# A change to a kernel

A Trainium2 kernel in raw Bass. Each change is traced through the code before it is run; then its result is given, and at the end why.

## The inputs

From the reference program:

~~~python
D_MODEL = 1024
BATCH = 1
SEQ = 512
DEPTH = 1
DEC_BATCH = 1
DEC_SEQ = 32
PAST_LEN = 256
CHUNK = 64
Q_BLOCK = 128
HEAD_DIM = 64
N_HEADS_A = 8
N_HEADS_B = 8
WIDTH_A = N_HEADS_A * HEAD_DIM
WIDTH_B = N_HEADS_B * HEAD_DIM
IDX_HEADS = 8
IDX_DIM = 64
TOPK_MAX = 256
ROPE_THETA = 500000.0
EPS = 1e-6
NEG_INF = -1e30
D_IN = 4 * WIDTH_A + IDX_HEADS * IDX_DIM + IDX_DIM + IDX_HEADS + 4 * WIDTH_B + 2 * D_MODEL
kernel_name = "dsa_stickbreaking_gated_hybrid_step"
_drawn_inputs = setup_inputs
def setup_inputs(seed: int = 0) -> dict:
    key = jax.random.key(seed)
    ks = jax.random.split(key, 16)
    nrm = lambda k, shape, scale: jax.random.normal(k, shape, jnp.float32) * scale
    return {
        "x_prompt": nrm(ks[0], (BATCH, SEQ, D_MODEL), 1.0),
        "x_sample": nrm(ks[1], (DEC_BATCH, DEC_SEQ, D_MODEL), 1.0),
        "cache_a_k": nrm(ks[2], (DEPTH, DEC_BATCH, PAST_LEN, N_HEADS_A, HEAD_DIM), 1.0),
        "cache_a_v": nrm(ks[3], (DEPTH, DEC_BATCH, PAST_LEN, N_HEADS_A, HEAD_DIM), 1.0),
        "cache_idx_k": nrm(ks[4], (DEPTH, DEC_BATCH, PAST_LEN, IDX_DIM), 1.0),
        "cache_b_k": nrm(ks[5], (DEPTH, DEC_BATCH, PAST_LEN, N_HEADS_B, HEAD_DIM), 1.0),
        "cache_b_v": nrm(ks[6], (DEPTH, DEC_BATCH, PAST_LEN, N_HEADS_B, HEAD_DIM), 1.0),
        "norm_g": 1.0 + nrm(ks[7], (DEPTH, D_MODEL), 0.02),
        "w_in": nrm(ks[8], (DEPTH, D_MODEL, D_IN), D_MODEL ** -0.5),
        "q_norm_g": 1.0 + nrm(ks[9], (DEPTH, HEAD_DIM), 0.02),
        "k_norm_g": 1.0 + nrm(ks[10], (DEPTH, HEAD_DIM), 0.02),
        "idx_k_norm_g": 1.0 + nrm(ks[11], (DEPTH, IDX_DIM), 0.02),
        "w_a_out": nrm(ks[12], (DEPTH, WIDTH_A, D_MODEL), WIDTH_A ** -0.5),
        "w_b_out": nrm(ks[13], (DEPTH, WIDTH_B, D_MODEL), WIDTH_B ** -0.5),
        "w_o": nrm(ks[14], (DEPTH, D_MODEL, D_MODEL), D_MODEL ** -0.5),
    }
def setup_inputs(seed=0):
    import zlib
    import numpy as np
    out = dict(_drawn_inputs(seed))
    spreads = {}
    factors = {'cache_b_k': 3.033, 'norm_g': 2.844, 'q_norm_g': 8.0, 'idx_k_norm_g': 2.759}
    for name, (base, spread) in spreads.items():
        noise = np.random.default_rng([zlib.crc32(name.encode()), seed]).standard_normal(out[name].shape)
        drawn = base * np.exp(spread * noise) if base else spread * noise
        out[name] = __import__('jax').numpy.asarray(drawn.astype(out[name].dtype))
    for name, factor in factors.items():
        out[name] = (out[name] * factor).astype(out[name].dtype)
    return out
~~~

## The kernel

This version passes the check below. Parts that the changes do not touch are left out, as marked.

~~~python
from contextlib import ExitStack
import numpy as np
import concourse.bass as bass
from concourse import mybir
F32 = mybir.dt.float32
F32R = mybir.dt.float32r
BF16 = mybir.dt.bfloat16
ALU = mybir.AluOpType
ACT = mybir.ActivationFunctionType
AX = mybir.AxisListType
P = 128
D = 1024
KC = D // P
SEQ, DEC, PAST = 512, 32, 256
NT = SEQ + DEC
HALF_NT = NT // 2
H, HD = 8, 64
PAIRS = H // 2
W = H * HD
EC = W // P
CHUNK = 64
TOPK_P = min(256, SEQ // 4)
TOPK_S = min(256, (PAST + DEC) // 4)
SKEYS = PAST + DEC
KEYS = SEQ + SKEYS
EPS = 1e-6
NEG = -1e30
TAKEN = -3e38
ROT = HD // 4
HR = ROT // 2
UC = 256
TILES = [(0, P), (P, P), (2 * P, P), (3 * P, P), (SEQ, DEC)]
QA, KA, VA, UA, QI = (W * i for i in range(5))
KI = QI + W
WI = KI + HD
QB = WI + H
KB, VB, UB = QB + W, QB + 2 * W, QB + 3 * W
GA = QB + 4 * W
GB = GA + D
KW = HD + H
FIRST = KW + W
FIRST_AT = NT + 1
CHUNK_COLS = FIRST_AT + FIRST
QOFF = {3: 0, 2: 512, 0: 896, 1: 1024}
PACK = 1280
KIND = {"vb": "tm", "ka": "tm", "qa": "tm", "va": "tm", "kb": "fm", "qb": "fm", "ub": "fm", "ua": "fm"}
COL = {"vb": VB, "kb": KB, "qb": QB, "ka": KA, "qa": QA, "va": VA, "ua": UA, "ub": UB}
UNITS = [(n, KIND[n[:2]]) for n in ("vb0", "vb1", "ka0", "ka1", "kb0", "kb1", "qb0", "qb1", "ub0", "qa0", "qa1", "ub1",
                                    "ua0", "ua1", "va0", "va1")]
N_PROJ = len(UNITS)
EARLY_GATES = 2
UNITS += [(f"gate{d}", "gate") for d in range(EARLY_GATES)]
GROUPED = len(UNITS)
# ... lines 54 to 59 left out
U = {name: i for i, (name, _) in enumerate(UNITS)}
GROUPS = []
FIRST_GROUP, LAST_GROUP = {}, {}
for _u in range(GROUPED):
# ... lines 64 to 66 left out
    else:
        GROUPS += [(_u, (f, h)) for f in range(UC // P) for h in range(2)]
    LAST_GROUP[_u] = len(GROUPS) - 1
def groups_of(*names):
    return [g for n in names for g in range(FIRST_GROUP[U[n]], LAST_GROUP[U[n]] + 1)]
STEPS = [(p, blocks) for p in range(PAIRS) for blocks in ((3,), (2,), (1, 0))]
N_STEPS = len(STEPS) + 1
BLOCK_COL = {3: 0, 2: 0, 1: 0, 0: 256}
DOT_FILL = groups_of("vb1")[4:] + groups_of("ka0")
DOTS_PER_FILL = 4
PRE_B = groups_of("ka1", "kb0", "kb1", "qb0")
B_SLOTS = 2 * (N_STEPS + 2)
B_FILL = groups_of("qb1", "ub0", "qa0", "qa1", "ub1", "ua0", "ua1")[:B_SLOTS]
POST_B = groups_of("va0")
A_FILL = groups_of("va1", "gate0", "gate1")
U_GROUPS = groups_of("ub0", "ub1", "ua0", "ua1")
assert DOT_FILL + PRE_B + B_FILL + POST_B + A_FILL == list(range(FIRST_GROUP[U["vb1"]] + 4, len(GROUPS)))
K_SQUARE, K_SCALE = 5, 12
Q_SQUARE, Q_ROTATE = 16, 22
def b_fill(t):
    return B_FILL[2 * t:2 * t + 2]
def a_fill(t):
    return A_FILL[t:t + 1]
def step_blocks(t):
    return STEPS[t][1] if t < len(STEPS) else ("s",)
def step_width(t):
    return SKEYS if t == len(STEPS) else sum(P * (i + 1) for i in step_blocks(t))
def turned_cols(t):
    return 128 * (step_blocks(t)[0] + 1) if step_blocks(t)[0] != 1 else 384
def turned_at(blocks, i, j):
    return P * j if len(blocks) == 1 else {(0, 0): 0, (1, 0): P, (1, 1): 2 * P}[(i, j)]
BANK = []
for _g in range(len(GROUPS)):
    if _g in DOT_FILL:
        BANK.append((6, 7, 4, 5)[DOT_FILL.index(_g) % 4])
    elif _g in PRE_B:
        BANK.append((6, 7, 2, 3)[PRE_B.index(_g) % 4])
    elif _g in B_FILL:
        BANK.append((7, 2, 3)[B_FILL.index(_g) % 3])
    elif _g in POST_B:
        BANK.append((7, 6)[POST_B.index(_g) % 2])
    elif _g in A_FILL:
        BANK.append(7)
    else:
        BANK.append(6 + _g % 2)
ON_ACT = [UNITS[u][0][0] in "vkq" for u, _ in GROUPS]
def outs_by(act, g):
    return sum(1 for k in range(g + 1) if ON_ACT[k] == act)
def bank_before(g):
    for p in range(g - 1, -1, -1):
        if BANK[p] == BANK[g]:
            return p
    return None
def unit_cols(u):
    return 2 * EC * P if UNITS[u][1] == "mix" else KC * UC
def raw_count(u):
    return 16 * (u // 2 + 1)
def sample_units(name):
    return sum(UNITS[v][1] == "tm" for v in range(U[name] + 1))
def big_index(u):
    return sum(kind != "mix" for _, kind in UNITS[:u])
ITEMS = ([("iq", p) for p in range(PAIRS)] + [("ik", 0), ("is", 0)]
         + [("ak", p) for p in range(PAIRS)] + [("ks", 0)]
         + [("aq", p) for p in range(PAIRS)] + [("qs", 0)])
I_ITEMS = range(0, 6)
K_ITEMS = range(6, 11)
Q_ITEMS = range(11, 16)
ITEM_BANK = [n % 6 for n in range(len(ITEMS))]
SCORED = [3, 2, 1, "s"]
SUM_FIRST = 6
DOTS = [(h, b) for b in SCORED[:3] for h in range(H)] + [(0, "s"), (4, "s")]
DOT_BANKS = 4
ROUNDS = {3: TOPK_P // 8, 2: TOPK_P // 8, 1: TOPK_P // 8, "s": TOPK_S // 8}
MIX_BANK = [4, 4, 4, 4, 4, 4, 0, 4]
def n_keys(b):
    return SKEYS if b == "s" else P * (b + 1)
def build(nc, x_kw_qi, cache_a_k, cache_a_v, cache_idx_k, cache_b_k, cache_b_v, q_norm_g, k_norm_g,
          idx_k_norm_g, rope_const, w_units, w_mixes,
          y_fm, new_a_k_p, new_a_v_p, new_idx_k_p, new_b_k_fm, new_b_v_p,
          new_a_k_s, new_a_v_s, new_idx_k_s, new_b_v_s):
    with ExitStack() as ctx:
        place = [(nc.sbuf_base + 63) // 64 * 64]
        def sb_at(name, cols, dt, at):
            return nc.alloc_sbuf_tensor_at(name, [P, cols], dt, offset=at)
        def sb(name, cols, dt=F32):
            at = place[0]
            place[0] += (4 * cols + 31) // 32 * 32
            return sb_at(name, cols, dt, at)
        def sem(name):
            return ctx.enter_context(nc.semaphore(name))
        def by(c, ap):
            return ap.rearrange("p (c n) -> p c n", c=c)
        xhi = by(KC, sb("xhi", KC * NT, F32R)[:, :])
        xlo = by(KC, sb("xlo", KC * NT, F32R)[:, :])
        raw = by(2, sb("raw", 2 * KC * UC)[:, :])
        whi = by(2, sb("whi", 2 * KC * UC, F32R)[:, :])
        wlo = by(2, sb("wlo", 2 * KC * UC, F32R)[:, :])
        at_v = place[0]
        vals = by(7, sb("vals", 7 * W)[:, :])
        at_q = place[0]
        q_flat = sb("q_flat", H * NT)[:, :]
        qP = by(PAIRS, q_flat[:, 0:PAIRS * NT])
        suA = by(PAIRS, q_flat[:, PAIRS * NT:H * NT])
        at_k = place[0]
        kT = by(PAIRS, sb("kT", PAIRS * KEYS)[:, :])
        at_tm = place[0]
        tm = by(5, sb("tm", 5 * D)[:, :])
        at_wk = place[0]
        wk_flat = sb("wk", 5 * PACK)[:, :]
        wk = by(5, wk_flat)
        at_o = place[0]
        oT_flat = sb("oT", 2 * PAIRS * NT)[:, :]
        oT = by(2 * PAIRS, oT_flat)
        bias = sb("bias", PACK)[:, :]
        bias_s = sb("bias_s", SKEYS)[:, :]
        bias_r = sb("bias_r", SKEYS)[:, :]
        low_part = bias_r[:, 0:UC]
        square = sb("square", W)[:, :]
        rot = by(2, sb("rot", 2 * 2 * 9 * ROT)[:, :])
        ident = sb("ident", P)[:, :]
        silu_tmp = sb("silu_tmp", HALF_NT)[:, :]
# ... lines 188 to 206 left out
        rsum = sb("rsum", 8)[:, :]
        assert place[0] <= nc.sbuf_usable_end, (place[0], nc.sbuf_usable_end)
        stages = [by(4, sb_at(f"stage{k}", 4 * CHUNK_COLS, F32, at)[:, :]) for k, at in enumerate((at_tm, at_wk))]
        fhi = by(KC, sb_at("fhi", KC * FIRST, F32R, at_v)[:, :])
        flo = by(KC, sb_at("flo", KC * FIRST, F32R, at_v + 4 * KC * FIRST)[:, :])
        assert at_v + 8 * KC * FIRST <= at_tm and 16 * CHUNK_COLS <= 16 * PACK
        x_square = by(4, oT_flat[:, 0:4 * NT])
# ... lines 214 to 217 left out
        past_i = oT_flat[:, 7 * NT + DEC:7 * NT + DEC + PAST]
        iq_flat = sb_at("iq_flat", H * NT, F32R, at_q)[:, :]
        iqT = by(H, iq_flat[:, 0:H * SEQ])
        iqS = by(H, iq_flat[:, H * SEQ:H * NT])
        iqS4 = by(2, iq_flat[:, H * SEQ:H * NT])
        ikT = by(2, sb_at("ikT", 2 * KEYS, F32R, at_k)[:, :])
        relus = by(4, wk_flat[:, 0:4 * SEQ])
        sig = wk_flat[:, 0:2048].rearrange("p (d r n) -> p d r n", d=2, r=2)
# ... lines 226 to 233 left out
        summed = by(2, wk_flat[:, 2 * NT:4 * NT])
        ohi = by(2 * PAIRS, sb_at("ohi", 2 * PAIRS * NT, F32R, at_tm)[:, :])
        olo = by(2 * PAIRS, sb_at("olo", 2 * PAIRS * NT, F32R, at_o)[:, :])
        mhi = by(KC, sb_at("mhi", KC * NT, F32R, at_v)[:, :])
        mlo = by(KC, sb_at("mlo", KC * NT, F32R, at_q + 4 * PAIRS * NT)[:, :])
        res = by(KC, sb_at("res", KC * NT, F32, at_tm)[:, :])
        assert at_v + 4 * KC * NT <= at_q + 4 * PAIRS * NT and at_q + 4 * PAIRS * NT + 4 * KC * NT <= at_tm
        PS = ctx.enter_context(nc.psum_tensor("PS", [P, 8 * 512], F32))
# ... lines 242 to 246 left out
        const_in, cache_i_in, cache_bk_in, cache_bv_in, cache_ak_in, cache_av_in, res_in = (
            sem(n) for n in ("const_in", "cache_i_in", "cache_bk_in", "cache_bv_in", "cache_ak_in", "cache_av_in",
                             "res_in"))
        w_hi, w_lo, const_ready = (sem(n) for n in ("w_hi", "w_lo", "const_ready"))
        x_sq, x_added, x_ss, x_mean, x_rs = (sem(n) for n in ("x_sq", "x_added", "x_ss", "x_mean", "x_rs"))
        x_hi, x_lo, f_hi, f_lo, x_st = (sem(n) for n in ("x_hi", "x_lo", "f_hi", "f_lo", "x_st"))
        f_hi0, chunk_done, xs_scaled, xn_hi, xn_lo = (
            sem(n) for n in ("f_hi0", "chunk_done", "xs_scaled", "xn_hi", "xn_lo"))
        kw_done, kw_raw_out, qi_done, qi_out, qi_rows = (
            sem(n) for n in ("kw_done", "kw_raw_out", "qi_done", "qi_out", "qi_rows"))
        r_wide_ready, rb_done, rb_out = (sem(n) for n in ("r_wide_ready", "rb_done", "rb_out"))
        sample_rows, group_done, group_act, group_dve = (
            sem(n) for n in ("sample_rows", "group_done", "group_act", "group_dve"))
        kw_tr, kw_out, ki_ss, ki_rs, i_rows = (sem(n) for n in ("kw_tr", "kw_out", "ki_ss", "ki_rs", "i_rows"))
        item_done, item_hi, item_lo, item_out = (sem(n) for n in ("item_done", "item_hi", "item_lo", "item_out"))
        dot_done, relu_done, acc_done = (sem(n) for n in ("dot_done", "relu_done", "acc_done"))
        topk_step, bias_done, bias_rep = (sem(n) for n in ("topk_step", "bias_done", "bias_rep"))
        k_rows, q_rows = sem("k_rows"), sem("q_rows")
        squared, summed_up, rooted, neg_done = (sem(n) for n in ("squared", "summed_up", "rooted", "neg_done"))
        z_begun, z_done, sig_done, scan_done, a_done, at_done, at_out, pv_done, pv_out = (
            sem(n) for n in ("z_begun", "z_done", "sig_done", "scan_done", "a_done", "at_done", "at_out", "pv_done", "pv_out"))
        lg_done, mx_done, e_done, p_done, pt_done, pt_out, av_done, av_out = (
            sem(n) for n in ("lg_done", "mx_done", "e_done", "p_done", "pt_done", "pt_out", "av_done", "av_out"))
        u_sig, o_hi, o_lo, q_turned = (sem(n) for n in ("u_sig", "o_hi", "o_lo", "q_turned"))
        gates_done, gates_sig, mix_done, mix_used, mixed, m_hi, m_lo = (
            sem(n) for n in ("gates_done", "gates_sig", "mix_done", "mix_used", "mixed", "m_hi", "m_lo"))
        y_done, y_out = sem("y_done"), sem("y_out")
        st_ki, st_kb, st_vb, st_ka, st_va, st_y = (sem(n) for n in ("st_ki", "st_kb", "st_vb", "st_ka", "st_va", "st_y"))
        act_chain, dve_chain, pool_chain = sem("act_chain"), sem("dve_chain"), sem("pool_chain")
        def wview(buf, uu):
            return by(2 * EC if UNITS[uu][1] == "mix" else KC, buf[:, uu % 2, 0:unit_cols(uu)])
        def rows_p(ap):
            ap = ap.rearrange("a b s h d -> (a b s) (h d)") if len(ap.shape) == 5 else ap.rearrange("a b s d -> (a b s) d")
            return ap.rearrange("(t p) n -> p t n", p=P)
        def rows_s(ap):
            return ap.rearrange("a b s h d -> (a b s) (h d)") if len(ap.shape) == 5 else ap.rearrange("a b s d -> (a b s) d")
        def halved(h):
            return slice(HALF_NT * h, HALF_NT * (h + 1))
        def stage(c):
            return stages[c // 4][:, c % 4, :]
        def x_of(c):
            return stage(c)[:, 1:FIRST_AT]
        def gain_of(c):
            return stage(c)[:, 0:1]
        def first_of(c):
            return stage(c)[:, FIRST_AT:CHUNK_COLS]
        def group_out_wait(eng, g):
            eng.wait_ge(group_act if ON_ACT[g] else group_dve, outs_by(ON_ACT[g], g))
        def gates_counted(d, f):
            return 2 * (d - EARLY_GATES) + f + 1
        def gates_sigmoid(d, f):
            return 2 * d + f + 1
        block = ctx.enter_context(nc.Block())
        @block.sync
        def _(sp):
            def load_unit(name):
                uu = U[name]
                if uu >= 2:
                    sp.wait_ge(w_lo, uu - 1)
                src = w_mixes[int(name[3:])] if UNITS[uu][1] == "mix" else w_units[big_index(uu)]
                sp.dma_start(raw[:, uu % 2, 0:unit_cols(uu)], src).then_inc(raw_ready[uu % 2], 16)
            sp.dma_start(stage(0)[:, 0:1 + HALF_NT], x_kw_qi[0][:, 0:1 + HALF_NT]).then_inc(x0_in, 16)
            sp.dma_start(stage(0)[:, 1 + HALF_NT:FIRST_AT], x_kw_qi[0][:, 1 + HALF_NT:FIRST_AT]).then_inc(x_in[0], 16)
            for c in range(1, KC):
                if c >= 2:
                    sp.wait_ge(x_in[max(c - 3, 0)], 16)
                sp.dma_start(stage(c), x_kw_qi[c]).then_inc(x_in[c], 16)
            load_unit("vb0")
            sp.dma_start(rope, rope_const).then_inc(const_in, 16)
            sp.dma_start(gk[:, 0, :], q_norm_g).then_inc(const_in, 16)
            sp.dma_start(gk[:, 1, :], k_norm_g).then_inc(const_in, 16)
            sp.dma_start(gk[:, 2, :], idx_k_norm_g).then_inc(const_in, 16)
            load_unit("vb1")
            sp.dma_start(past_i, cache_idx_k).then_inc(cache_i_in, 16)
            load_unit("ka0")
            load_unit("ka1")
            sp.wait_ge(qi_done, 5)
            sp.dma_start(vals[:, 4:6, :], rows_p(cache_b_v)).then_inc(cache_bv_in, 16)
            load_unit("kb0")
            sp.wait_ge(i_rows, 1)
            sp.dma_start(rows_p(new_idx_k_p), tm[:, 0:4, W:W + HD]).then_inc(st_ki, 16)
            sp.dma_start(rows_s(new_idx_k_s), tm[0:DEC, 4, W:W + HD]).then_inc(st_ki, 16)
            load_unit("kb1")
            sp.wait_ge(sample_rows, sample_units("vb1"))
            group_out_wait(sp, LAST_GROUP[U["vb1"]])
            sp.dma_start(rows_p(new_b_v_p), vals[:, 0:4, :]).then_inc(st_vb, 16)
            sp.dma_start(rows_s(new_b_v_s), vals[0:DEC, 6, :]).then_inc(st_vb, 16)
            load_unit("qb0")
            sp.wait_ge(dot_done, len(DOTS))
            sp.dma_start(kT[:, :, NT:KEYS], cache_b_k).then_inc(cache_bk_in, 16)
            load_unit("qb1")
            load_unit("ub0")
            load_unit("qa0")
            group_out_wait(sp, LAST_GROUP[U["kb1"]])
            sp.dma_start(new_b_k_fm, kT[:, :, 0:NT]).then_inc(st_kb, 16)
            load_unit("qa1")
            load_unit("ub1")
            sp.wait_ge(k_rows, 1)
            sp.dma_start(rows_p(new_a_k_p), tm[:, 0:4, W:2 * W]).then_inc(st_ka, 16)
            sp.dma_start(rows_s(new_a_k_s), tm[0:DEC, 4, W:2 * W]).then_inc(st_ka, 16)
            for name in ("ua0", "ua1", "va0", "va1"):
                load_unit(name)
            sp.wait_ge(z_done, N_STEPS)
            sp.wait_ge(st_kb, 16)
            sp.dma_start(kT[:, :, SEQ:SEQ + PAST], cache_a_k).then_inc(cache_ak_in, 16)
            load_unit("gate0")
            sp.wait_ge(pv_done, N_STEPS)
            sp.dma_start(vals[:, 4:6, :], rows_p(cache_a_v)).then_inc(cache_av_in, 16)
            load_unit("gate1")
            sp.wait_ge(sample_rows, sample_units("va1"))
            group_out_wait(sp, LAST_GROUP[U["va1"]])
            sp.dma_start(rows_p(new_a_v_p), vals[:, 0:4, :]).then_inc(st_va, 16)
            sp.dma_start(rows_s(new_a_v_s), vals[0:DEC, 6, :]).then_inc(st_va, 16)
            sp.wait_ge(bias_done, 1)
            for r in range(4):
                sp.dma_start(bias_r[32 * r:32 * r + 32, :], bias_s[0:DEC, :]).then_inc(bias_rep, 16)
            for name, _ in UNITS[U["gate2"]:]:
                load_unit(name)
                if name == "out1":
                    sp.wait_ge(mix_done, D // P)
                    sp.dma_start(res, x_kw_qi.rearrange("c p n -> p c n")[:, :, 1:FIRST_AT]).then_inc(res_in, 16)
            for g in range(2 * KC):
# ... lines 369 to 376 left out
        def _(pe):
            PASSES = ((0, 0), (0, 1), (1, 0))
            xpart, wpart, fpart = (xhi, xlo), (whi, wlo), (fhi, flo)
            pe.wait_ge(const_ready, 3)
            for _ in range(12):
                pe.transpose(ps[:, 5, 0:P], ident, ident)
            for k, (a, b) in enumerate(((0, 0), (1, 0), (0, 1))):
                if k == 0:
                    pe.wait_ge(x_hi0, 1)
                    pe.wait_ge(f_hi0, 1)
                elif k == 1:
                    pe.wait_ge(x_lo, 1)
                else:
# ... lines 390 to 440 left out
            def group(g):
                uu, part = GROUPS[g]
                if g == FIRST_GROUP[uu]:
                    pe.wait_ge(w_lo, uu + 1)
                if g == PRE_B[2]:
                    pe.wait_ge(relu_done, len(DOTS))
# ... lines 447 to 449 left out
                if UNITS[uu][1] == "tm" and part == 4:
                    if uu == 0:
                        pe.wait_ge(x_st, KC + 1)
                    for c in range(KC):
                        for b in range(2):
                            mm = pe.matmul(bank[0:2 * DEC, 0:UC], xst[:, c, :], wview(wpart[b], uu)[:, c, :],
                                           start=(c + b == 0), stop=(c + b == KC))
                    mm.then_inc(group_done, 1)
                    return
                k = 0
                for c in range(KC):
                    if g == 0:
                        pe.wait_ge(xn_lo, c + 1)
                    for a, b in PASSES:
# ... lines 464 to 471 left out
                        k += 1
                mm.then_inc(group_done, 1)
            def unit(name):
                for g in groups_of(name):
                    group(g)
# ... lines 477 to 592 left out
            for t in range(N_STEPS + 2):
# ... lines 594 to 596 left out
                if t >= 2:
                    if t == 2:
                        group_out_wait(pe, max(g for g in range(B_FILL[0]) if BANK[g] == 6))
                        pe.wait_ge(cache_bv_in, 16)
                        pe.wait_ge(sample_rows, sample_units("vb1"))
                        group_out_wait(pe, LAST_GROUP[U["vb1"]])
                    weigh_pair(t - 2, aT, at_out, pv_out, pv_done)
                group(mine[0])
# ... lines 605 to 622 left out
            def logits(t):
# ... lines 624 to 646 left out
                last.then_inc(lg_done, 1)
            def gate(d, f, halves=(0, 1)):
                uu = U[f"gate{d}"]
                if f == 0:
                    pe.wait_ge(w_lo, uu + 1)
                if d > EARLY_GATES:
                    pe.wait_ge(gates_sig, gates_sigmoid(d - 1, f))
# ... lines 654 to 660 left out
                if halves[-1] == 1:
                    mm.then_inc(gates_done, 1)
            for t in range(N_STEPS + 2):
                if t < N_STEPS:
# ... lines 665 to 667 left out
                if t == N_STEPS:
                    pe.wait_ge(mx_done, N_STEPS)
                    gate(EARLY_GATES, 0)
                if 1 <= t <= N_STEPS:
                    turn(t - 1, prob, p_done, pt_out, pt_done)
                if t == N_STEPS + 1:
                    gate(EARLY_GATES, 1, (0,))
                if t >= 2:
                    if t == 2:
                        group_out_wait(pe, LAST_GROUP[U["va0"]])
                    if t == N_STEPS + 1:
                        pe.wait_ge(cache_av_in, 16)
                        pe.wait_ge(sample_rows, sample_units("va1"))
                    if t == 8:
                        group_out_wait(pe, LAST_GROUP[U["va1"]])
                    weigh_pair(t - 2, probT, pt_out, av_out, av_done)
            gate(EARLY_GATES, 1, (1,))
            opart, mpart = (ohi, olo), (mhi, mlo)
            def mix(d):
                uu = U[f"mix{d}"]
                pe.wait_ge(w_lo, uu + 1)
                if d == 0:
                    pe.wait_ge(o_lo, 2 * PAIRS + 1)
                    pe.wait_ge(pt_out, N_STEPS)
                    group_out_wait(pe, LAST_GROUP[U["gate1"]])
                elif MIX_BANK[d] == 0:
                    pe.wait_ge(gates_sig, gates_sigmoid(D // P - 1, 1))
                else:
                    pe.wait_ge(mix_used, d if MIX_BANK[d - 1] == 4 else d - 1)
                for br in range(2):
                    for h in range(2):
                        k = 0
                        for c in range(EC):
                            for a, b in PASSES:
# ... lines 702 to 704 left out
                                k += 1
                mm.then_inc(mix_done, 1)
            for d in range(D // P):
                mix(d)
                if d + EARLY_GATES + 1 < D // P:
                    for f in range(2):
                        gate(d + EARLY_GATES + 1, f)
            def out_group(g, chunks):
                e, h = divmod(g, 2)
                uu = U[f"out{e // 2}"]
                for c in chunks:
                    for a, b in PASSES:
                        mm = pe.matmul(ps[:, g % 8, 0:HALF_NT], wview(wpart[b], uu)[:, c, P * (e % 2):P * (e % 2) + P],
                                       mpart[a][:, c, halved(h)], start=(c + a + b == 0), stop=(c == KC - 1 and a == 1))
                return mm
            pe.wait_ge(mix_used, D // P - 1)
            pe.wait_ge(m_lo, D // P - 1)
            pe.wait_ge(w_lo, U["out0"] + 1)
            for g in range(3):
                out_group(g, range(KC - 1))
            pe.wait_ge(m_lo, D // P)
            for g in range(3):
                out_group(g, [KC - 1]).then_inc(y_done, 1)
            pe.wait_ge(mix_used, D // P)
            for g in range(3, 2 * KC):
                if g % 4 == 0:
                    pe.wait_ge(w_lo, U[f"out{g // 4}"] + 1)
                if g >= 8:
                    pe.wait_ge(y_out, g - 7)
                out_group(g, range(KC)).then_inc(y_done, 1)
        @block.scalar
        def _(act):
            chain = [0]
            def link(ins):
                chain[0] += 1
                ins.then_inc(act_chain, 1)
                act.wait_ge(act_chain, chain[0])
            def w_high(name):
                uu = U[name]
                act.wait_ge(raw_ready[uu % 2], raw_count(uu))
                if uu >= 2:
                    v = uu - 2
                    kind, d = UNITS[v][1], UNITS[v][0][4:] if UNITS[v][1] == "gate" else UNITS[v][0][3:]
                    if v < GROUPED:
                        act.wait_ge(group_done, LAST_GROUP[v] + 1)
                    elif kind == "gate":
                        act.wait_ge(gates_done, gates_counted(int(d), 1))
                    elif kind == "mix":
                        act.wait_ge(mix_done, int(d) + 1)
                    else:
                        act.wait_ge(y_done, 4 * (int(d) + 1))
                n = unit_cols(uu)
                act.activation(whi[:, uu % 2, 0:n], raw[:, uu % 2, 0:n], ACT.Copy).then_inc(w_hi, 1)
            act.dma_start(first_of(0), x_kw_qi[0][:, FIRST_AT:CHUNK_COLS]).then_inc(f_in, 16)
            act.wait_ge(const_ready, 2)
            act.activation(mx[:, 0:2], unity, ACT.Square)
            for c in range(KC):
                if c == 0:
                    act.wait_ge(x0_in, 16)
                    act.activation(xhi[:, 0, halved(0)], x_of(0)[:, halved(0)], ACT.Copy, scale=gain_of(0)).then_inc(x_hi0, 1)
                act.wait_ge(x_in[c], 16)
                if c >= SUM_FIRST:
                    act.wait_ge(x_added, c - 3)
                    act.activation(x_square[:, c % 4, :], x_of(c), ACT.Square).then_inc(x_sq, 1)
                if c == 0:
                    act.activation(xhi[:, 0, halved(1)], x_of(0)[:, halved(1)], ACT.Copy, scale=gain_of(0)).then_inc(x_hi, 1)
                else:
                    act.activation(xhi[:, c, :], x_of(c), ACT.Copy, scale=gain_of(c)).then_inc(x_hi, 1)
                if c >= 1:
                    act.activation(fhi[:, c, :], first_of(c), ACT.Copy).then_inc(f_hi, 1)
                if c < SUM_FIRST:
                    if c >= 4:
                        act.wait_ge(x_added, c - 3)
                    act.activation(x_square[:, c % 4, :], x_of(c), ACT.Square).then_inc(x_sq, 1)
            w_high("vb0")
# ... lines 780 to 787 left out
            def normed_high(c):
                act.wait_ge(xs_scaled, c + 1)
                if c < KC - 1:
                    act.wait_ge(chunk_done, c + 1)
                else:
                    act.wait_ge(qi_done, 5)
                act.activation(xhi[:, c, :], x_of(c), ACT.Copy).then_inc(xn_hi, 1)
# ... lines 795 to 813 left out
            def evacuate(g):
                uu, part = GROUPS[g]
                name = UNITS[uu][0]
                act.wait_ge(group_done, g + 1)
                bank = ps[:, BANK[g], :]
                if UNITS[uu][1] == "fm":
                    f, h = part
                    dst = (kT if name[0] == "k" else qP)[:, 2 * int(name[2]) + f, halved(h)]
                    act.activation(dst, bank[:, 0:HALF_NT], ACT.Copy,
                                   scale=1.0 if name[0] == "k" else HD ** -0.5).then_inc(group_act, 1)
                    return
                t, n = part, TILES[part][1]
                c = UC * int(name[2])
                if name[0] == "v":
                    dst = vals[0:n, t if t < 4 else 6, c:c + UC]
                else:
                    c += W if name[:2] == "ka" else 0
                    dst = tm[0:n, t, c:c + UC]
                if g == FIRST_GROUP[U["va0"]]:
                    act.wait_ge(st_vb, 32)
                if g == FIRST_GROUP[U["ka0"]]:
                    act.wait_ge(st_ki, 32)
                ins = act.activation(dst, bank[0:n, 0:UC], ACT.Copy)
                if t == 4:
                    k = sample_units(name)
                    if k >= 2:
                        act.wait_ge(sample_rows, k - 1)
                    ins = act.activation(low_part[0:DEC, :], bank[DEC:2 * DEC, 0:UC], ACT.Copy)
                ins.then_inc(group_act, 1)
            def sigmoid_u(g):
                k = U_GROUPS.index(g)
                act.wait_ge(group_done, g + 1)
                if k >= 1:
                    group_out_wait(act, U_GROUPS[k - 1])
                act.activation(silu_tmp, ps[:, BANK[g], 0:HALF_NT], ACT.Sigmoid).then_inc(u_sig, 1)
            def unit_next(g):
                if g == LAST_GROUP[GROUPS[g][0]]:
                    w_high(UNITS[GROUPS[g][0] + 2][0])
            def filled(g):
                if ON_ACT[g]:
                    evacuate(g)
                elif UNITS[GROUPS[g][0]][0][0] == "u":
                    sigmoid_u(g)
                unit_next(g)
# ... lines 858 to 889 left out
            def square_tile(t, c, k, name):
                n = TILES[t][1]
                group_out_wait(act, FIRST_GROUP[U[name]] + t)
                if t == 4:
                    act.wait_ge(sample_rows, sample_units(name))
                if k >= 2:
                    act.wait_ge(summed_up, k - 1)
                act.activation(squares[k % 2][0:n, :], tm[0:n, t, c:c + W], ACT.Square).then_inc(squared, 1)
# ... lines 898 to 900 left out
                    square_tile(k - K_SQUARE, W, k - K_SQUARE, "ka1")
            def sigmoids(t):
                act.wait_ge(z_done, t + 1)
                if t >= 2:
                    act.wait_ge(a_done, t - 1)
                    act.wait_ge(at_done, t - 1)
                n = step_width(t)
                act.activation(rest[:, t % 2, :, 0:n], ps[:, 0:2, 0:n], ACT.Sigmoid, scale=-1.0).then_inc(neg_done, 1)
                act.activation(sig[:, t % 2, :, 0:n], ps[:, 0:2, 0:n], ACT.Sigmoid).then_inc(sig_done, 1)
# ... lines 910 to 922 left out
            def turned(t, dst, done, used, out):
                act.wait_ge(done, t + 1)
                if t >= 2:
                    act.wait_ge(used, t - 1)
                dst = dst[:, t % 2]
                if t < len(STEPS):
                    n = turned_cols(t)
                    last = act.activation(dst[:, :, 0:n], ps[:, 4:6, 0:n], ACT.Copy)
                else:
                    act.activation(dst[:, :, 0:256], ps[:, 4:6, 0:256], ACT.Copy)
                    last = act.activation(dst[0:DEC, :, 256:384], ps[0:DEC, 4:6, 256:384], ACT.Copy)
                last.then_inc(out, 1)
            def query_squares(slot):
                if Q_SQUARE <= slot < Q_SQUARE + 5:
                    square_tile(slot - Q_SQUARE, 0, 5 + slot - Q_SQUARE, "qa1")
# ... lines 938 to 974 left out
            def exps(t):
                act.wait_ge(mx_done, t + 1)
                if t >= 2:
                    act.wait_ge(p_done, t - 1)
                k = 4 * (t % 2)
                for r in range(2):
                    for i in step_blocks(t):
                        o, n = (0, SKEYS) if i == "s" else (BLOCK_COL[i], n_keys(i))
                        pr = prob[:, t % 2, r, o:o + n]
                        last = act.activation(pr, pr, ACT.Exp, bias=nmx[:, k:k + 1], accum_out=esum[:, k:k + 1])
                        k += 1
                last.then_inc(e_done, 1)
            def high_b(c):
                act.wait_ge(pv_out, 5)
                act.activation(ohi[:, PAIRS + c, :], oT[:, PAIRS + c, :], ACT.Copy).then_inc(o_hi, 1)
            def high_a(c):
                if c < PAIRS:
                    act.wait_ge(av_out, c + 1)
                    act.activation(ohi[:, c, 0:SEQ], oT[:, c, 0:SEQ], ACT.Copy).then_inc(o_hi, 1)
                else:
                    act.wait_ge(av_out, PAIRS + 1)
                    act.activation(ohi[:, 0:PAIRS, SEQ:NT], oT[:, 0:PAIRS, SEQ:NT], ACT.Copy).then_inc(o_hi, 1)
# ... lines 997 to 1016 left out
            for d in range(EARLY_GATES):
                group_out_wait(act, LAST_GROUP[U[f"gate{d}"]])
                act.activation(gring[d], gring[d], ACT.Sigmoid).then_inc(gates_sig, 2)
            def sigmoid_gate(d):
                if d == EARLY_GATES:
                    act.wait_ge(pt_done, N_STEPS)
                else:
                    act.wait_ge(mixed, d - 2)
                for f in range(2):
                    act.wait_ge(gates_done, gates_counted(d, f))
                    act.activation(by(2, gring[d % 3][:, f, :]), ps[:, 2 * f:2 * f + 2, 0:HALF_NT],
                                   ACT.Sigmoid).then_inc(gates_sig, 1)
# ... lines 1029 to 1048 left out
        def _(dve):
            chain = [0]
            def link(ins):
                chain[0] += 1
                ins.then_inc(dve_chain, 1)
                dve.wait_ge(dve_chain, chain[0])
            def w_low(name):
                uu = U[name]
                dve.wait_ge(w_hi, uu + 1)
                n = unit_cols(uu)
                dve.tensor_tensor(wlo[:, uu % 2, 0:n], raw[:, uu % 2, 0:n], whi[:, uu % 2, 0:n].bitcast(F32),
                                  ALU.subtract).then_inc(w_lo, 1)
            def x_low(c):
                if c == 0:
# ... lines 1063 to 1073 left out
            def x_sums(c):
                dve.wait_ge(x_sq, c + 1)
                if c == 0:
                    dve.tensor_copy(x_sum[:, 0:NT], x_square[:, 0, :]).then_inc(x_added, 1)
                else:
                    dve.wait_ge(x_added, c)
                    last = dve.tensor_tensor(x_sum[:, 0:NT], x_sum[:, 0:NT], x_square[:, c % 4, :], ALU.add)
                    if c < KC - 1:
                        last.then_inc(x_added, 1)
                    else:
                        link(last)
                        dve.tensor_copy(x_sum[:, NT:NT + DEC], x_sum[:, SEQ:NT]).then_inc(x_added, 1)
# ... lines 1086 to 1098 left out
            def scaled(c):
                dve.scalar_tensor_tensor(x_of(c), x_of(c), gain_of(c), rB, ALU.mult, ALU.mult).then_inc(xs_scaled, 1)
# ... lines 1101 to 1108 left out
            def rotate(x, tt):
                n, T, nh = x.shape[0], x.shape[1], x.shape[2]
                a = rot[0:n, 0, 0:T * nh * ROT].rearrange("p (t h r) -> p t h r", t=T, h=nh)
                b = rot[0:n, 1, 0:T * nh * ROT].rearrange("p (t h r) -> p t h r", t=T, h=nh)
                def table(c0, c1):
                    return rope[0:n, tt, c0:c1].unsqueeze(2).to_broadcast([n, T, nh, c1 - c0])
                dve.tensor_tensor(a, x[:, :, :, 0:ROT], table(0, ROT), ALU.mult)
                dve.tensor_tensor(b[:, :, :, 0:HR], x[:, :, :, HR:ROT], table(ROT, ROT + HR), ALU.mult)
                link(dve.tensor_tensor(b[:, :, :, HR:ROT], x[:, :, :, 0:HR], table(ROT + HR, 2 * ROT), ALU.mult))
                link(dve.tensor_tensor(x[:, :, :, 0:ROT], a, b, ALU.add))
            def heads(n, t0, t1, c, nh):
                return tm[0:n, t0:t1, c:c + HD * nh].rearrange("p t (h d) -> p t h d", h=nh)
# ... lines 1121 to 1166 left out
            def evacuate(g):
                uu, (f, h) = GROUPS[g]
                name = UNITS[uu][0]
                bank = ps[:, BANK[g], 0:HALF_NT]
                if name[0] == "g":
                    dve.wait_ge(group_done, g + 1)
                    ins = dve.tensor_copy(gring[int(name[4:])][:, f, halved(h)], bank)
                else:
                    dve.wait_ge(u_sig, U_GROUPS.index(g) + 1)
                    su = suA if name[1] == "a" else suB
                    ins = dve.tensor_tensor(su[:, 2 * int(name[2]) + f, halved(h)], bank, silu_tmp, ALU.mult)
                ins.then_inc(group_dve, 1)
            def filled(g):
                if not ON_ACT[g]:
                    evacuate(g)
            def unit_next(g):
                if g is not None and g == LAST_GROUP[GROUPS[g][0]]:
                    w_low(UNITS[GROUPS[g][0] + 2][0])
            def scores(b):
                return bias_s[0:DEC, :] if b == "s" else bias[:, QOFF[b]:QOFF[b] + n_keys(b)]
# ... lines 1187 to 1206 left out
            def topk_half():
                todo = sorted(SCORED, key=lambda b: rounds_done[b] - ROUNDS[b])
                topk(*todo[:2])
            def topk_end():
                assert rounds_done == ROUNDS
                dve.wait_ge(topk_step, steps[0])
                for b in SCORED:
                    last = dve.tensor_scalar(scores(b), scores(b), 0.9 * TAKEN, NEG, ALU.is_gt, ALU.mult)
                last.then_inc(bias_done, 1)
            filling = [None]
            def fill(g):
                filled(g)
                if filling[0] is not None:
                    unit_next(filling[0])
                filling[0] = g
# ... lines 1222 to 1258 left out
            def mean_squares(t, k):
                n = TILES[t][1]
                dve.wait_ge(squared, k + 1)
                if k >= 5:
                    dve.wait_ge(rooted, 5)
                link(dve.tensor_reduce(nss[0:n, t, :], squares[k % 2][0:n, :].rearrange("p (h d) -> p h d", h=H), AX.X, ALU.add))
                dve.tensor_scalar(nss[0:n, t, :], nss[0:n, t, :], 1.0 / HD, EPS, ALU.mult, ALU.add).then_inc(summed_up, 1)
            def half_heads(n, t0, t1, c, half):
                return heads(n, t0, t1, c + half * W // 2, 4)
            def norm_scale(c, half):
                for n, t0, t1 in ((P, 0, 4), (DEC, 4, 5)):
                    v = half_heads(n, t0, t1, c, half)
                    root = nrs[0:n, t0:t1, 4 * half:4 * half + 4].unsqueeze(3).to_broadcast([n, t1 - t0, 4, HD])
                    last = dve.tensor_tensor(v, v, root, ALU.mult)
                link(last)
            def norm_gain(c, half, a):
                for n, t0, t1 in ((P, 0, 4), (DEC, 4, 5)):
                    v = half_heads(n, t0, t1, c, half)
                    gain = gk[0:n, a, :].unsqueeze(1).unsqueeze(1).to_broadcast([n, t1 - t0, 4, HD])
                    last = dve.tensor_tensor(v, v, gain, ALU.mult)
                link(last)
            def rotate_tiles(c, first):
                if first:
                    rotate(heads(P, 0, 2, c, H), slice(0, 2))
                else:
                    rotate(heads(P, 2, 4, c, H), slice(2, 4))
                    rotate(heads(DEC, 4, 5, c, H), slice(4, 5))
# ... lines 1286 to 1298 left out
            def scan(t):
                dve.wait_ge(neg_done, t + 1)
                for r in range(2):
                    parts = [(0, SKEYS)] if t == len(STEPS) else [(BLOCK_COL[i], n_keys(i)) for i in STEPS[t][1]]
                    for o, n in parts:
                        v = rest[:, t % 2, r, o:o + n][:, ::-1]
                        last = dve.tensor_tensor_scan(v, v, v, 1.0, ALU.mult, ALU.min)
                last.then_inc(scan_done, 1)
            def weighed(n, done, out, c0, su):
                dve.wait_ge(done, 3 * n + 3 if n < PAIRS else N_STEPS)
                group_out_wait(dve, U_GROUPS[(0 if c0 else 2 * PAIRS) + (2 * n + 2 if n < PAIRS else 2 * PAIRS) - 1])
                if n < PAIRS:
                    ins = dve.tensor_tensor(oT[:, c0 + n, 0:SEQ], ps[:, 6, :], su[:, n, 0:SEQ], ALU.mult)
                else:
                    ins = dve.tensor_tensor(oT[:, c0:c0 + PAIRS, SEQ:NT], by(PAIRS, ps[:, 6, 0:PAIRS * DEC]),
                                            su[:, :, SEQ:NT], ALU.mult)
                ins.then_inc(out, 1)
# ... lines 1316 to 1366 left out
            def normed(t):
                dve.wait_ge(e_done, t + 1)
                blocks = step_blocks(t)
                k = 4 * (t % 2)
                link(dve.reciprocal(rsum[:, k:k + 2 * len(blocks)], esum[:, k:k + 2 * len(blocks)]))
                for r in range(2):
                    for i in blocks:
                        o, n = (0, SKEYS) if i == "s" else (BLOCK_COL[i], n_keys(i))
                        pr = prob[:, t % 2, r, o:o + n]
                        last = dve.tensor_scalar(pr, pr, rsum[:, k:k + 1], None, ALU.mult)
                        k += 1
                last.then_inc(p_done, 1)
            def low(count, v):
                dve.wait_ge(o_hi, count)
                dve.tensor_tensor(olo[v], oT[v], ohi[v].bitcast(F32), ALU.subtract).then_inc(o_lo, 1)
# ... lines 1382 to 1403 left out
            for d in range(D // P):
                if d + EARLY_GATES < D // P:
                    if d + EARLY_GATES + 1 < D // P:
                        w_low(f"gate{d + EARLY_GATES + 1}")
                    else:
                        w_low("mix6")
                dve.wait_ge(mix_done, d + 1)
                dve.wait_ge(gates_sig, gates_sigmoid(d, 1))
                for f in range(2):
# ... lines 1413 to 1428 left out
            for g in range(2 * KC):
                e, h = divmod(g, 2)
                dve.wait_ge(y_done, g + 1)
                v = res[:, e, halved(h)]
                dve.tensor_tensor(v, v, ps[:, g % 8, 0:HALF_NT], ALU.add).then_inc(y_out, 1)
# ... lines 1434 to 1436 left out
        def _(pool):
            chain = [0]
            def link(ins):
                chain[0] += 1
                ins.then_inc(pool_chain, 1)
                pool.wait_ge(pool_chain, chain[0])
# ... lines 1443 to 1449 left out
            def inverse_root(out, sums, cols):
                link(pool.tensor_scalar(sums, sums, 1.0 / HD, EPS, ALU.mult, ALU.add))
                return pool.tensor_tensor(out, sums, halves[0:sums.shape[0], 0:cols], ALU.pow)
# ... lines 1453 to 1475 left out
            def add_sample(name):
                group_out_wait(pool, LAST_GROUP[U[name]])
                c = UC * int(name[2])
                if name[0] == "v":
                    dst = vals[0:DEC, 6, c:c + UC]
                else:
                    c += W if name[:2] == "ka" else 0
                    dst = tm[0:DEC, 4, c:c + UC]
                pool.tensor_tensor(dst, dst, low_part[0:DEC, :], ALU.add).then_inc(sample_rows, 1)
            add_sample("vb0")
            def weights(t):
                pool.wait_ge(scan_done, t + 1)
                pool.wait_ge(sig_done, t + 1)
                n = step_width(t)
                v = sig[:, t % 2, :, 0:n - 1]
                pool.tensor_tensor(v, v, rest[:, t % 2, :, 1:n], ALU.mult).then_inc(a_done, 1)
            def filled(g):
                name = UNITS[GROUPS[g][0]][0]
                if UNITS[GROUPS[g][0]][1] == "tm" and g == LAST_GROUP[U[name]]:
                    add_sample(name)
            def roots(k):
                t = k % 5
                n = TILES[t][1]
                pool.wait_ge(summed_up, k + 1)
                pool.tensor_tensor(nrs[0:n, t, :], nss[0:n, t, :], halves[0:n, 0:H], ALU.pow).then_inc(rooted, 1)
# ... lines 1501 to 1516 left out
_INS = ["x_kw_qi", "cache_a_k", "cache_a_v", "cache_idx_k", "cache_b_k", "cache_b_v", "q_norm_g", "k_norm_g",
        "idx_k_norm_g", "rope_const", "w_units", "w_mixes"]
_OUTS = [(P, KC, NT),
         (1, 1, SEQ, H, HD), (1, 1, SEQ, H, HD), (1, 1, SEQ, HD), (P, PAIRS, NT), (1, 1, SEQ, H, HD),
         (1, 1, DEC, H, HD), (1, 1, DEC, H, HD), (1, 1, DEC, HD), (1, 1, DEC, H, HD)]
def rope_tables():
    half = HR
    freq = np.float32(500000.0) ** (-np.arange(half, dtype=np.float32) / np.float32(half))
    pos = np.zeros((5, P), np.float32)
    pos[0:4] = np.arange(SEQ, dtype=np.float32).reshape(4, P)
    pos[4, 0:DEC] = PAST + np.arange(DEC, dtype=np.float32)
    ang = pos[:, :, None] * freq[None, None, :].astype(np.float32)
    cos, sin = np.cos(ang), np.sin(ang)
    table = np.concatenate([cos, cos, -sin, sin], axis=-1).astype(np.float32)
    return np.ascontiguousarray(table.transpose(1, 0, 2))
def by_partition(w):
    rows, cols = w.shape
    return w.reshape(rows // P, P, cols).transpose(1, 0, 2)
# ... lines 1535 to 1540 left out
    for name, kind in UNITS:
        if kind in ("tm", "fm"):
# ... lines 1543 to 1550 left out
    def keys(name):
        rows = np.asarray(inputs[name])[0, 0]
        return rows.reshape(PAST, PAIRS, 2, HD).transpose(2, 3, 1, 0).reshape(P, PAIRS, PAST)
# ... lines 1554 to 1559 left out
def kernel(**inputs):
# ... lines 1561 to 1565 left out
    for name in _INS:
# ... lines 1567 to 1573 left out
        args.append(nc.dram_tensor(f"in_{name}", a.shape, mybir.dt.from_np(a.dtype), kind="ExternalInput").ap())
    for i, shape in enumerate(_OUTS):
        args.append(nc.dram_tensor(f"out_{i}", shape, F32, kind="ExternalOutput").ap())
# ... lines 1577 to 1586 left out
~~~

## The check

Each version is built for the chip and then run in the instruction-level simulator with its race detector on. The run must end, and the outputs must be finite and agree with the reference within bounds. A version can fail by a data race, a semaphore race, a deadlock, NaN or inf, wrong values, a read of memory that it has not written, or a refusal by the build. The simulator fills memory that was never written with NaN and refuses most reads of bytes that still belong to an earlier tile.

## Change 1, to the kernel above

~~~diff
--- before.py
+++ after.py
@@ -158,9 +158,10 @@
             return ap.rearrange("p (c n) -> p c n", c=c)
         xhi = by(KC, sb("xhi", KC * NT, F32R)[:, :])
         xlo = by(KC, sb("xlo", KC * NT, F32R)[:, :])
+        at_raw = place[0]
         raw = by(2, sb("raw", 2 * KC * UC)[:, :])
         whi = by(2, sb("whi", 2 * KC * UC, F32R)[:, :])
-        wlo = by(2, sb("wlo", 2 * KC * UC, F32R)[:, :])
+        wlo = by(2, sb_at("wlo", 2 * KC * UC, F32R, at_raw)[:, :])
         at_v = place[0]
         vals = by(7, sb("vals", 7 * W)[:, :])
         at_q = place[0]
@@ -275,6 +276,16 @@
         act_chain, dve_chain, pool_chain = sem("act_chain"), sem("dve_chain"), sem("pool_chain")
         def wview(buf, uu):
             return by(2 * EC if UNITS[uu][1] == "mix" else KC, buf[:, uu % 2, 0:unit_cols(uu)])
+        def unit_through(eng, v):
+            kind, name = UNITS[v][1], UNITS[v][0]
+            if v < GROUPED:
+                eng.wait_ge(group_done, LAST_GROUP[v] + 1)
+            elif kind == "gate":
+                eng.wait_ge(gates_done, gates_counted(int(name[4:]), 1))
+            elif kind == "mix":
+                eng.wait_ge(mix_done, int(name[3:]) + 1)
+            else:
+                eng.wait_ge(y_done, 4 * (int(name[3:]) + 1))
         def rows_p(ap):
             ap = ap.rearrange("a b s h d -> (a b s) (h d)") if len(ap.shape) == 5 else ap.rearrange("a b s d -> (a b s) d")
             return ap.rearrange("(t p) n -> p t n", p=P)
@@ -302,7 +313,7 @@
             def load_unit(name):
                 uu = U[name]
                 if uu >= 2:
-                    sp.wait_ge(w_lo, uu - 1)
+                    unit_through(sp, uu - 2)
                 src = w_mixes[int(name[3:])] if UNITS[uu][1] == "mix" else w_units[big_index(uu)]
                 sp.dma_start(raw[:, uu % 2, 0:unit_cols(uu)], src).then_inc(raw_ready[uu % 2], 16)
             sp.dma_start(stage(0)[:, 0:1 + HALF_NT], x_kw_qi[0][:, 0:1 + HALF_NT]).then_inc(x0_in, 16)
@@ -743,16 +754,7 @@
                 uu = U[name]
                 act.wait_ge(raw_ready[uu % 2], raw_count(uu))
                 if uu >= 2:
-                    v = uu - 2
-                    kind, d = UNITS[v][1], UNITS[v][0][4:] if UNITS[v][1] == "gate" else UNITS[v][0][3:]
-                    if v < GROUPED:
-                        act.wait_ge(group_done, LAST_GROUP[v] + 1)
-                    elif kind == "gate":
-                        act.wait_ge(gates_done, gates_counted(int(d), 1))
-                    elif kind == "mix":
-                        act.wait_ge(mix_done, int(d) + 1)
-                    else:
-                        act.wait_ge(y_done, 4 * (int(d) + 1))
+                    unit_through(act, uu - 2)
                 n = unit_cols(uu)
                 act.activation(whi[:, uu % 2, 0:n], raw[:, uu % 2, 0:n], ACT.Copy).then_inc(w_hi, 1)
             act.dma_start(first_of(0), x_kw_qi[0][:, FIRST_AT:CHUNK_COLS]).then_inc(f_in, 16)
~~~

### Trace

1. The diff, hunk by hunk.
 - Hunk 1 records `at_raw` before `raw` is placed, and places `wlo` at `at_raw`, not in new space. The buffers are `raw` (F32, 2 slots of KC*UC = 2048 columns) and `wlo` (F32R, same shape).
 - Hunk 2 adds `unit_through(eng, v)`, which waits on `group_done`, `gates_done`, `mix_done` or `y_done`.
 - Hunk 3 changes SP's `load_unit`: the wait `w_lo >= uu - 1` becomes `unit_through(sp, uu - 2)`.
 - Hunk 4 replaces the inline waits of ACT's `w_high` by `unit_through(act, uu - 2)`.

2. Space and extent. `raw` takes 4*2*2048 = 16384 bytes per partition. `wlo` has the same count of 4-byte elements, so it covers exactly `raw`, slot on slot. `place[0]` no longer grows for `wlo`, so everything from `at_v` moves down by 16384 bytes. The printed overlays are relative to `at_v`, `at_q`, `at_k`, `at_tm`, `at_wk` and `at_o`, whose mutual distances do not change. The size asserts between them hold as before, and less space is used in total.

3. Is the in-place subtraction sound? `w_low` runs `dve.tensor_tensor(wlo[:, uu % 2, 0:n], raw[:, uu % 2, 0:n], whi[...].bitcast(F32), ALU.subtract)`. Output and first input are the same bytes in the same order. The Trainium skill's VectorE page gives fp32 tensor_tensor the 1x mode only, so no second port runs half a pattern ahead, and each element is read before it is written. Partition starts are all 0. The result is raw - whi as before. ACT's read of `raw` comes first, by `dve.wait_ge(w_hi, uu + 1)`.

4. Hunk 4 check. For v < GROUPED both forms wait `group_done >= LAST_GROUP[v] + 1`. The gate name "gate5" gives `name[4:]` = "5", and "mix3" or "out1" gives `name[3:]` = "3" or "1". The values match the removed lines. `unit_through` is defined before the engine blocks and calls `gates_counted` only at run time of the builder, after that function exists. This hunk has the same effect.

5. Does the new load wait protect the bytes? A load of unit uu overwrites the slot that now holds the low part of unit uu-2. PE reads it through `wview(wpart[b], uu)` in that unit's groups. For a grouped unit the load waits for the last group's `group_done`. PE itself waited `w_lo >= uu + 1` before the first group, so the earlier DVE write and ACT read of that slot come first as well. Matmuls complete in program order by the skill's TensorE page, so one count on the last matmul covers the earlier ones. The data order is sound. What it costs is that SP stops much longer at each load, and SP issues other transfers behind those loads.

6. Numbers for the SP queue. Units: vb0 = 0, vb1 = 1, ka0 = 2, ka1 = 3, kb0 = 4, kb1 = 5. A "tm" unit has parts 0 to 4 (`part == 4` is the sample tile; the list line itself is left out, but the five TILES and the assert on `FIRST_GROUP[U["vb1"]] + 4` fit). Groups: vb0 is 0-4, vb1 5-9, ka0 10-14, ka1 15-19.
 - `load_unit("ka0")` waits `group_done >= 5`.
 - `load_unit("ka1")` waits `group_done >= 10`.
 - `load_unit("kb0")` waits `group_done >= 15`, that is, all of ka0's groups. Before the change it waited only `w_lo >= 3`, the splitting of ka0.

7. Early loads. Can ka0 and ka1 be loaded? vb0 needs its own load, `xn_lo` and `x_st`. Group 9 is `groups_of("vb1")[4:]`, the first entry of DOT_FILL, so it runs among the index dots. Those need `cache_i_in`, whose transfer SP issues before `load_unit("ka0")`, and the constants, issued before vb1. Nothing printed there lies behind the ka0 or ka1 load. These two trips close.

8. The trip for kb0. What does SP issue after it? In order: `load_unit("kb0")`, `sp.wait_ge(i_rows, 1)`, then the two stores that increment `st_ki` by 16 each. Who needs `st_ki`? ACT's `evacuate`: `if g == FIRST_GROUP[U["ka0"]]: act.wait_ge(st_ki, 32)`. So ACT cannot evacuate group 10 until both stores, which stand behind the kb0 load, have finished.

9. Can PE finish group 14 without the evacuation of group 10? DOT_FILL is groups 9, 10, 11, 12, 13, 14, with banks `(6, 7, 4, 5)[index % 4]`: 9→6, 10→7, 11→4, 12→5, 13→6, 14→7. So `bank_before(14)` is 10: group 14 overwrites bank 7, which still holds group 10's result. Group 14 must be ordered after ACT's evacuation of group 10. The wait line of `group` is among the left-out lines 447 to 449, but the order itself is required by the passing version, since otherwise group 14's matmul would race with ACT's read of bank 7.

10. A second link of the same kind. Fills come between dots, `DOTS_PER_FILL = 4`, and the dots use `DOT_BANKS = 4` banks that must be drained before reuse. `relu_done` is awaited by PE in the printed `if g == PRE_B[2]`; which engine drains each dot bank is in left-out lines, so this link is not relied on.

11. The circle with values.
 - SP at `load_unit("kb0")`: `group_done >= 15`.
 - PE at group 14: bank 7 free, so `group_act` must reach the count of group 10. `group_done` stands at 14 at most.
 - ACT at evacuation of group 10: `st_ki >= 32`, which stands at 0.
 - `st_ki` is raised only by SP's two stores, behind its blocked wait.
 No engine other than SP issues those stores in the printed code. ACT's queue is in order, so later work on it cannot pass. In the old version SP waited `w_lo >= 3`, which needs no ka0 group, so the stores went out and ACT proceeded.

12. Remaining loads. kb1 waits ka1's groups (`group_done >= 20`), whose group 17 waits `relu_done` of all dots; `cache_b_k` is behind kb1 and qb0, but is needed only in the stick-breaking part. `cache_a_k` is behind `load_unit("va1")`, which waits ua1's groups, ahead of the A part. These show no closed circle in printed lines, and are not reached.

13. Weighing. The aliasing is sound in bytes and in order: no race is met before the stop, since the new waits are stronger than the old. The circle of step 11 does not depend on timing: every schedule arrives at SP stuck at kb0, PE at group 14 or before, ACT at group 10's evacuation. It rests on one unseen wait; the bank table forces the order. The forecast is a deadlock early in the run, at the ka0 unit, before any output is complete.

Verdict before the run: it deadlocks (chance of passing: 3 in 100).

### Result

The version deadlocked.

~~~text
DeadlockException: Deadlock detected!
simulate(): machine quiescent with 49 timeline(s) still parked — deadlock:
  core 0 I-129: parked on SemWait { wait: SyncWait { sync_type: semaphore, id: 147, ant_name: Some("group_done"), wait_mode: sem_ge_imm, wait_value: Some(15), wait_reg: None }, receive_overhead_ns: 0 }
  core 0 I-4770: parked on SemWait { wait: SyncWait { sync_type: semaphore, id: 201, ant_name: Some("st_ki"), wait_mode: sem_ge_imm, wait_value: Some(32), wait_reg: None }, receive_overhead_ns: 8 }
  core 0 I-5615: parked on SemWait { wait: SyncWait { sync_type: semaphore, id: 160, ant_name: Some("relu_done"), wait_mode: sem_ge_imm, wait_value: Some(9), wait_reg: None }, receive_overhead_ns: 7 }
  core 0 I-6562: parked on SemWait { wait: SyncWait { sync_type: semaphore, id: 148, ant_name: Some("group_act"), wait_mode: sem_ge_imm, wait_value: Some(15), wait_reg: None }, receive_overhead_ns: 35 }
[cut]
~~~

## Trying a fix

Step 11 found this circle: SP's I-129 waits for `group_done` 15 at `load_unit("kb0")`, while I-4770 is ACT's wait for `st_ki` 32. The repair must issue both `st_ki` stores before that load; the stronger load wait stays, because `wlo` shares `raw`.

~~~diff
--- before.py
+++ after.py
@@ -334,8 +334,8 @@
             sp.wait_ge(qi_done, 5)
             sp.dma_start(vals[:, 4:6, :], rows_p(cache_b_v)).then_inc(cache_bv_in, 16)
-            load_unit("kb0")
             sp.wait_ge(i_rows, 1)
             sp.dma_start(rows_p(new_idx_k_p), tm[:, 0:4, W:W + HD]).then_inc(st_ki, 16)
             sp.dma_start(rows_s(new_idx_k_s), tm[0:DEC, 4, W:W + HD]).then_inc(st_ki, 16)
+            load_unit("kb0")
             load_unit("kb1")
             sp.wait_ge(sample_rows, sample_units("vb1"))
~~~

The stores then wait only for `i_rows`, so `st_ki` reaches 32, group 10 is evacuated and `group_done` can reach 15. No count or address changes. A later load could still hold back a transfer that its own wait needs, but the printed order shows none: `cache_b_k`, `st_vb`, `cache_a_k` and `res` serve later work. Left-out waits on `st_ka`, `st_va` or `bias_rep` remain the risk, and likely a small one. Chance of passing: 88 in 100.

The patched version passed the check.

The run confirms that the `st_ki` stores ahead of `load_unit("kb0")` break the circle, though not on a chip. The patch cures the fault and keeps the change whole; it gives up issuing kb0's load before the `i_rows` wait. "The stores then wait only for `i_rows`" is too strong: SP also passes `group_done >= 10` at `load_unit("ka1")` and `qi_done >= 5` first. "The repair must issue both `st_ki` stores before that load" is too strong as well: stores issued from another engine's queue, ahead of anything there that waits for them, would also break the circle. In this run no left-out wait closed another one.

## Why change 1 failed

The rule is queue order: an instruction behind an engine's blocked wait cannot be issued, so a load that waits for a unit's groups must not stand before a store which those groups need. Before the change, kb0's load waited `w_lo >= 3`, which needs vb0's groups and none of ka0's, so the same SP order was safe. A chip would likely hang as well, since the circle consists of real semaphore waits.

The trace in hindsight. Steps 8 and 11 decided it. Step 9 rested on the unseen bank wait of `group` and took group 14's bank 7 as the link that holds PE. The wait for `relu_done` at 9 in the message makes step 10's link, set aside there because its lines are left out, the likelier first stop of PE, though the message does not name the engine that waits there and PE's own waits among the dots are not printed; step 13's "at group 14 or before" allows for it. The deadlock itself settles step 7: SP got past the ka0 and ka1 loads. The patched version supports steps 2, 3, 5 and 12 in the simulator, since it keeps the aliasing and the stronger waits.

To carry over. When a queued instruction is made to wait for a later event, as here a load that must wait for the consumer of a shared buffer, list everything queued behind it on the same engine, and check whether that event, through any engine in between, needs one of them.
